# A change to a kernel

A Trainium2 kernel in Tile. Each change is traced through the code before it is run; then its result is given, and at the end why.

## The inputs

From the reference program:

~~~python
D_MODEL = 2048
BATCH = 1
SEQ = 512
DEPTH = 1
CONV_WIDTH = D_MODEL // 2
CONV_KERNEL = 31
ATTN_WIDTH = D_MODEL - CONV_WIDTH
N_HEADS = 16
HEAD_DIM = ATTN_WIDTH // N_HEADS
MIX_WIDTH = CONV_WIDTH + ATTN_WIDTH
DILATED_PATTERNS = ((128, 1), (512, 4), (2048, 16))
SPLITS = (CONV_WIDTH, CONV_WIDTH, CONV_WIDTH, ATTN_WIDTH, ATTN_WIDTH, ATTN_WIDTH, ATTN_WIDTH)
IN_WIDTH = sum(SPLITS)
SPLIT_POINTS = tuple(int(i) for i in np.cumsum(SPLITS)[:-1])
RMS_EPS = 1e-6
LN_EPS = 1e-5
MASK_VALUE = -1e30
kernel_name = "hybrid_conformer_conv_dilated_attn"
_drawn_inputs = setup_inputs
def setup_inputs(seed: int = 0) -> dict:
    key = jax.random.key(seed)
    ks = jax.random.split(key, 13)
    f32 = jnp.float32
    nrm = lambda k, shape, scale: jax.random.normal(k, shape, f32) * scale
    return {
        "x": nrm(ks[0], (BATCH, SEQ, D_MODEL), 1.0),
        "norm_g": 1.0 + nrm(ks[1], (DEPTH, D_MODEL), 0.02),
        "w_in": nrm(ks[2], (DEPTH, D_MODEL, IN_WIDTH), D_MODEL ** -0.5),
        "conv_w": nrm(ks[3], (DEPTH, CONV_KERNEL, CONV_WIDTH), CONV_KERNEL ** -0.5),
        "conv_b": nrm(ks[4], (DEPTH, CONV_WIDTH), 0.01),
        "conv_norm_g": 1.0 + nrm(ks[5], (DEPTH, CONV_WIDTH), 0.02),
        "conv_norm_b": nrm(ks[6], (DEPTH, CONV_WIDTH), 0.01),
        "conv_pw_w": nrm(ks[7], (DEPTH, CONV_WIDTH, CONV_WIDTH), CONV_WIDTH ** -0.5),
        "conv_pw_b": nrm(ks[8], (DEPTH, CONV_WIDTH), 0.01),
        "q_norm_g": 1.0 + nrm(ks[9], (DEPTH, HEAD_DIM), 0.02),
        "k_norm_g": 1.0 + nrm(ks[10], (DEPTH, HEAD_DIM), 0.02),
        "w_out": nrm(ks[11], (DEPTH, MIX_WIDTH, D_MODEL), MIX_WIDTH ** -0.5),
    }
def setup_inputs(seed=0):
    import zlib
    import numpy as np
    out = dict(_drawn_inputs(seed))
    spreads = {}
    factors = {'norm_g': 6.809,
     'conv_b': 36.335,
     'conv_norm_g': 33.959,
     'conv_norm_b': 64.0,
     'conv_pw_b': 52.396,
     'q_norm_g': 8.0,
     'k_norm_g': 8.0}
    for name, (base, spread) in spreads.items():
        noise = np.random.default_rng([zlib.crc32(name.encode()), seed]).standard_normal(out[name].shape)
        drawn = base * np.exp(spread * noise) if base else spread * noise
        out[name] = jnp.asarray(drawn.astype(out[name].dtype))
    for name, factor in factors.items():
        out[name] = (out[name] * factor).astype(out[name].dtype)
    return out
~~~

## The kernel

This version passes the check below. Parts that the changes do not touch are left out, as marked.

~~~python
import math
from contextlib import ExitStack
import numpy as np
import concourse.bass as bass
import concourse.tile as tile
from concourse import mybir
from concourse._compat import with_exitstack
F32 = mybir.dt.float32
R32 = mybir.dt.float32r
F16 = mybir.dt.float16
BF16 = mybir.dt.bfloat16
I32 = mybir.dt.int32
AF = mybir.ActivationFunctionType
OP = mybir.AluOpType
AX = mybir.AxisListType
P = 128
S = 512
D = 2048
C = 1024
KC = D // P
NT = S // P
TAPS = 31
DH = 64
# ... lines 24 to 26 left out
SLOTS = 35
LP = 4
H = S // 2
WARM = 9
KU = 4
PERIOD = {0: 32, 1: 32}
PHASE = 2
START = 180
NORM_FROM = 37
PACE = 1230
RMS_EPS = 1e-6
LN_EPS = 1e-5
QK_SHIFT = 10
P_SHIFT = 14
V_SHIFT = 13
G_SHIFT = 8
# ... lines 43 to 49 stand in the diff
SUM_FROM = 58
SUM_STEP = 10
PACE_2 = 1480
MEASURE = 12
IN_W1 = [g for g in GROUPS if g[0] in ("vg", "q", "k", "v", "ag", "bg")]
def count_table():
    d = 384 + np.arange(P)[:, None] - np.arange(S)[None, :]
    n = np.zeros(d.shape)
    for window, step in ((128, 1), (512, 4), (2048, 16)):
        n += (d >= 0) & (d <= window) & (d % step == 0)
    return np.where(n > 0, np.log(np.maximum(n, 1.0)), -1e30).astype(np.float32)
class Weighed:
    def __init__(self, engine):
        self.engine, self.load = engine, 0.0
    def __getattr__(self, name):
        def call(out, src, *args, **kw):
            n = max(math.prod(a.shape[1:]) for a in (out, src) if hasattr(a, "shape"))
            self.load += (START if n >= H else START // 2) + n * 25 // 24
            return getattr(self.engine, name)(out, src, *args, **kw)
        return call
@with_exitstack
def layer(ctx: ExitStack, tc: tile.TileContext, xt, w1, w2, w3, g_in, conv_w, conv_b,
          ln_g, ln_b, pw_b, q_g, k_g, table, out):
    nc = tc.nc
    A, G, T = nc.scalar, nc.gpsimd, nc.tensor
    V = Weighed(nc.vector)
    pool = lambda name, bufs, **kw: ctx.enter_context(tc.tile_pool(name=name, bufs=bufs, **kw))
    PS = bass.MemoryType.PSUM
    const = pool("const", 1)
    raw_pool = pool("raw", RING)
    part_pool = pool("parts", PARTS)
    slots = pool("slots", SLOTS)
    tmp = pool("tmp", 4)
    small = pool("small", 4)
    wide = pool("wide", 8)
    att = pool("att", 4)
# ... lines 86 to 88 left out
    def slot(name):
        return slots.tile([P, S], F32, name=name, tag="slot")
    def wide_tile(name, shape, dt):
        return wide.tile(shape, dt, name=name, tag="wide")
    def temp(name, dt=F32, shape=None):
        return tmp.tile(shape or [P, S], dt, name=name, tag="tmp")
    def col(name, **kw):
        return small.tile([P, 1], F32, name=name, **kw)
    calendar = {}
    clock = [-1]
    def after(n, fn):
        calendar.setdefault(clock[0] + max(n, 1), []).append(fn)
# ... lines 101 to 106 left out
    A.activation(small.tile([P, 1], F32, name="warm", bufs=1), ones[:, 0:1], AF.Copy)
# ... lines 108 to 123 left out
    G.iota(jp, pattern=[[1, P]], base=0, channel_multiplier=-1)
    ident = const.tile([P, P], F16, name="ident")
    V.tensor_scalar(ident, jp, 0.0, None, op0=OP.is_equal)
    def load_consts():
        for t, src in ((cw, conv_w), (cb, conv_b), (lng, ln_g), (lnb, ln_b), (pwb, pw_b), (tab, table)):
            nc.sync.dma_start(t, src)
        for t, src in ((qg, q_g), (kg, k_g)):
# ... lines 131 to 137 left out
        G.tensor_tensor(ap, ap, half.to_broadcast(list(ap.shape)), op=OP.pow)
    def pow2_floor(ap):
        V.tensor_scalar(ap.bitcast(I32), ap.bitcast(I32), 0x7F800000, None, op0=OP.bitwise_and)
    def score_consts():
        V.tensor_mul(gp, qg, kg)
        V.tensor_reduce(gmax, gp, axis=AX.X, op=OP.max, apply_absolute_value=True)
# ... lines 144 to 146 left out
        V.tensor_scalar(gp, gp, ginv, None, op0=OP.mult)
        f = 2.0 ** (-2 * QK_SHIFT) * DH ** -0.5
        V.tensor_scalar(sc, gmax, f, None, op0=OP.mult)
        V.tensor_scalar(nsc, gmax, -f, None, op0=OP.mult)
        V.tensor_scalar(tab, tab, ginv, 1.0 / f, op0=OP.mult, op1=OP.mult)
    junk = const.tile([P, KU * S], mybir.dt.uint8, name="junk")
    def row_squares(src, acc, n, scale=1.0):
        with nc.allow_low_precision(reason="a bound"):
            A.activation(junk[:, :n], src, AF.Square, scale=scale, accum_out=acc)
    def bound(name, sums, done, top=TOP):
        bufs = 8 if name == "w" else 1
        scale = small.tile([P, 1], F32, name=f"{name}s", bufs=bufs)
        inv = small.tile([P, 1], F32, name=f"{name}i", bufs=bufs)
        n = sums.shape[-1]
        def sum_up():
            ps = s_ps.tile([P, S], F32, name="ps_s")
            T.matmul(ps[:, 0:n], ones16, sums, start=True, stop=True)
            V.tensor_reduce(scale, ps[:, 0:n], axis=AX.X, op=OP.add)
            G.tensor_scalar(scale, scale, 1e-30, 2.0 ** (-2 * top), op0=OP.max, op1=OP.mult)
            rsqrt(scale)
        def finish():
            pow2_floor(scale)
            V.reciprocal(inv, scale)
            done(scale, inv)
        after(2, sum_up)
        after(4, finish)
    gs = const.tile([P, KC], F32, name="gs")
    xinv = const.tile([P, 1], F32, name="xinv")
    def x_consts():
        gsq = small.tile([P, 1], BF16, name="gsq", bufs=1)
        row_squares(gcol, gsq, KC)
        def done(scale, inv):
            V.tensor_scalar(gs, gcol, scale, None, op0=OP.mult)
            V.tensor_copy(xinv, inv)
        after(2, lambda: bound("g", gsq, done, G_SHIFT))
    scales = {}
    def u_consts():
        usq = small.tile([P, 2], BF16, name="usq", bufs=1)
        row_squares(lng, usq[:, 0:1], 8, scale=33.0 * 2 ** 0.5)
        row_squares(lnb, usq[:, 1:2], 8, scale=2 ** 0.5)
        after(2, lambda: bound("u", usq, lambda s, i: scales.update(u=(s, i))))
    units = []
    for kind, g in GROUPS:
# ... lines 190 to 196 stand in the diff
    for i, un in enumerate(units):
        of_group.setdefault(un[3:], []).append(i)
    n_exact = FIRST * KC // KU
    n_plain = of_group["wa", 0][0]
    raw, parts, sums, to_measure, wscale = {}, {}, {}, {}, {}
    def load(i, cuts=(0, KU)):
        if i < len(units):
            w, g, p = units[i][:3]
            raw[i] = raw_pool.tile([P, KU, S], F32, name="wf")
            for a, b in zip(cuts, cuts[1:]):
                load_part(i, a, b)
    def load_part(i, a, b):
        w, g, p = units[i][:3]
        nc.sync.dma_start(raw[i][:, a:b, :], w[g, :, p * KU + a:p * KU + b, :])
    def measure(i):
        if n_exact <= i < len(units):
            group = units[i][3:]
            mine = of_group[group]
            j = mine.index(i)
            if group not in sums:
                sums[group] = small.tile([P, len(mine)], BF16, name="wsum")
                to_measure[group] = len(mine)
            row_squares(raw[i].rearrange("p k n -> p (k n)"), sums[group][:, j:j + 1], KU * S)
            to_measure[group] -= 1
            if not to_measure[group]:
                after(4, lambda: bound("w", sums.pop(group), lambda s, v: wscale.update({group: (s, v)}),
                                       TOP - (group[0] == "wa" or group in SEVEN)))
    def exact_hi(n):
        i, k = divmod(n, KU)
        wt = parts[i, k] = part_pool.tile([P, 2, S], R32, name="wr", tag="part")
        A.activation(wt[:, 0], raw[i][:, k], AF.Copy)
    def exact_lo(n):
        i, k = divmod(n, KU)
        wt = parts[i, k]
        V.tensor_tensor(wt[:, 1], raw[i][:, k], wt[:, 0].bitcast(F32), op=OP.subtract)
        if k == KU - 1:
            raw.pop(i)
            load(i + RING)
            after(max(6, 32 - 3 * i - 5 * (8 - RING)), lambda: measure(i + RING))
    def split_hi(i):
        if i < n_plain:
            parts[i] = [part_pool.tile([P, KU, S], F16, name=n, tag="part") for n in ("wh", "wl")]
            A.activation(parts[i][0], raw[i], AF.Copy, scale=wscale[units[i][3:]][0])
    def of_next(i):
        return units[min(i + 4, len(units) - 1)][3:]
# ... lines 242 to 247 left out
    def split16(src, scale, name):
        t = slots.tile([P, 2, S], F16, name=name, tag="slot")
        A.activation(t[:, 0, :], src, AF.Copy, scale=scale)
        after(1, lambda: V.scalar_tensor_tensor(t[:, 1, :], src, scale, t[:, 0, :], op0=OP.mult, op1=OP.subtract))
        return t[:, 0, :], t[:, 1, :]
# ... lines 253 to 266 left out
            h, l = (slots.tile([P, S], R32, name=n, tag="slot") for n in ("hh", "hl"))
        g = gcol[:, k:k + 1]
        A.activation(h, x, AF.Copy, scale=g)
        V.scalar_tensor_tensor(l, x, g, h.bitcast(F32), op0=OP.mult, op1=OP.subtract)
# ... lines 271 to 286 left out
    def sum_x(j):
        k = j + 4 * (j // 4)
        (b11, b12), (b21, b22) = ((t[:, :H], t[:, H:]) for t in (xn.pop(k), xn.pop(k + 4)))
        t12, t34 = temp("xs"), temp("xs")
        t1, t2, t3, t4 = t12[:, :H], t12[:, H:], t34[:, :H], t34[:, H:]
# ... lines 292 to 298 left out
        both = lambda t: t.rearrange("p (n t) -> p n t", n=2)
# ... lines 300 to 327 left out
    def tri(ps, a, b, first, last, more=False):
# ... lines 329 to 375 left out
        A.activation(t, ps, AF.Silu, scale=evac_scale(group))
# ... lines 377 to 382 left out
    def norm_qk(store, z, sq, n, to):
        ss = small.tile([P, 8], F32, name="ss")
        got = {}
# ... lines 386 to 390 left out
        def scale():
# ... lines 392 to 413 left out
        A.activation(sq, ps, AF.Square, scale=r)
# ... lines 415 to 433 left out
    def conv():
# ... lines 435 to 461 left out
        mean = s_ps.tile([P, S], F32, name="ps_s")
# ... lines 463 to 465 left out
        A.activation(mean_sb, mean, AF.Copy, scale=1.0 / C)
        acc = None
        yield 2
        acc2 = slot("lnacc2")
        squares = []
        for i in range(8):
            V.tensor_sub(cv[i], cv[i], mean_sb)
            if len(squares) > 1:
                V.tensor_add(acc2, acc2, squares.pop(0))
            if i == 0:
                A.activation(acc2, cv[i], AF.Square)
            else:
                squares.append(temp("lnsq"))
                A.activation(squares[-1], cv[i], AF.Square)
            yield 1 + i % 2
        while squares:
            yield 1
            V.tensor_add(acc2, acc2, squares.pop(0))
# ... lines 484 to 486 left out
        c = small.tile([P, NT], F32, name="lncol")
        row = temp("lnrow")
        for _ in token_rsqrt(acc2, C, LN_EPS, c, row):
            yield 2
        yield 2
        for i in range(8 + 2):
            if i < 8:
                V.tensor_mul(cv[i], cv[i], row)
            if 1 <= i < 8 + 1:
                A.activation(cv[i - 1], cv[i - 1], AF.Silu, scale=lng[:, i - 1:i], bias=lnb[:, i - 1:i])
            yield 1
# ... lines 498 to 528 stand in the diff
        b21, b22 = (y[below][:, f:f + H] for f in (0, H))
        t12, t34 = slot("ysum"), slot("ysum")
        t1, t2, t3, t4 = t12[:, :H], t12[:, H:], t34[:, :H], t34[:, H:]
        V.tensor_sub(t1, b11, b12)
        V.tensor_sub(t3, b12, b22)
        def rest():
            V.tensor_add(t2, b22, t1)
# ... lines 536 to 573 stand in the diff
            y = bg.pop(i)
            V.scalar_tensor_tensor(y, ob.pop(i), oscale[i // 4], y, op0=OP.mult, op1=OP.mult)
            put_y(f"b{i // 4}", i % 4, y)
    def two_heads(pair):
        hf, p4 = divmod(pair, 4)
        halves = (slice(0, DH), slice(DH, P))
        st = [small.tile([P, 4 * NT], F32, name=f"st{a}") for a in range(2)]
        top, neg, total, root = ([t[:, j * NT:(j + 1) * NT] for t in st] for j in range(4))
        x = [att.tile([P, ALL], F32, name="sx", tag="att") for _ in range(2)]
        got = {}
        def scores(tiles):
            ps = {}
            for group in tiles:
                for a in range(2):
                    bank = s_ps.tile([P, S], F32, name="ps_s")
                    for n, i in enumerate(group):
# ... lines 590 to 592 left out
            for i in order:
                w = WIDTH[i]
                for n, (q, k) in enumerate(((0, 0), (0, 1), (1, 0))):
                    for a, rows in enumerate(halves):
                        T.matmul(ps[i, a], qk["q", hf][p4 // 2][rows, p4 % 2, q, i * P:w],
                                 qk["k", hf][p4 // 2][rows, p4 % 2, k, :w], start=n == 0, stop=n == 2)
            for i in order:
                w = WIDTH[i]
                for a in range(2):
                    V.tensor_tensor_reduce(x[a][:, FROM[i]:FROM[i] + w], ps[i, a], tab[:, S - w:], scale=1.0, scalar=-3e38,
                                           op0=OP.add, op1=OP.max, accum_out=top[a][:, i:i + 1])
        def shift(a):
            V.tensor_scalar(neg[a], top[a], nsc, None, op0=OP.mult)
        def exps(a, i):
            xi = x[a][:, FROM[i]:FROM[i] + WIDTH[i]]
            A.activation(xi, xi, AF.Exp, scale=sc, bias=neg[a][:, i:i + 1], accum_out=total[a][:, i:i + 1])
        def roots(a):
            V.tensor_scalar(total[a], total[a], 2.0 ** -P_SHIFT, None, op0=OP.mult)
            V.reciprocal(root[a], total[a])
        def high(a, i):
            if i == 0:
                got["p", a] = att.tile([P, 2 * ALL], F16, name="hl", tag="att")
            xi = x[a][:, FROM[i]:FROM[i] + WIDTH[i]]
            hi, r = got["p", a][:, FROM[i]:FROM[i] + WIDTH[i]], root[a][:, i:i + 1]
            A.activation(hi, xi, AF.Copy, scale=r)
# ... lines 618 to 621 left out
        def turn(a):
            got["t", a] = att.tile([P, 2 * ALL // P, P], F16, name="pt", tag="att")
            nc.sync.dma_start(got["t", a], got["p", a], transpose=True)
        def values():
            got["o"] = po = s_ps.tile([P, S], F32, name="ps_o", tag="ps_s")
# ... lines 627 to 641 left out
        plan = [(0, lambda: scores(((3,),))), (3, lambda: scores(((0, 2), (1,))))]
# ... lines 643 to 650 left out
    def end_pair(pair):
        for fn in to_come.pop(pair, ()):
            fn()
    def attention(hf):
        start = max(clock[0] + 28, max(at_pair.values(), default=0) + PERIOD[0])
        start += (PHASE - start) % 8
        for p4 in range(4):
            at_pair[4 * hf + p4] = start + p4 * PERIOD[hf]
            def begin(pair=4 * hf + p4):
                end_pair(pair - 1)
                plan, values, put = two_heads(pair)
                to_come[pair] = values, put
                for n, fn in plan:
# ... lines 664 to 668 left out
            after(at_pair[4 * hf + p4] - clock[0], begin)
    def evac(group, m, ps):
        kind, g = group
        i = 4 * g + m
        if kind == "vg":
            evac_vg(g, m, ps)
        elif kind == "bg":
            evac_gate(bg, group, m, ps)
            after(1, lambda: gate_o(i))
        elif kind == "ag":
            evac_gate(ag, group, m, ps)
        elif kind in "qk":
            evac_qk(g, m, ps, kind == "k")
        elif kind == "v":
            evac_v(g, m, ps)
        elif kind == "pw":
            t = temp("ya")
            V.tensor_scalar(t, ps, evac_scale(group), pwb[:, i:i + 1], op0=OP.mult, op1=OP.add)
            y = ag.pop(i)
            def gate():
                V.tensor_mul(y, y, t)
                put_y("a", i, y)
            after(1, gate)
        elif kind == "wb":
            r = res[i // 2][:, i % 2]
            V.scalar_tensor_tensor(r, ps, evac_scale(group), r, op0=OP.mult, op1=OP.add)
# ... lines 695 to 704 stand in the diff
    def run_conv():
        pace = PACE_2 if 0 < min(at_pair.values(), default=0) <= clock[0] else PACE
        V.load = min(max(V.load - pace, -pace), 4 * pace)
        wait[0] -= 1
        while (V.load < 0 or wait[1]) and wait[0] <= 0:
            n = next(convolution, 1)
            if n:
                wait[0] = n
    banks = {}
    def exact_matmuls(n):
        s, second = divmod(n, 2)
        i, kk = divmod(s, KU)
        k = s % KC
        group = units[i][3:]
# ... lines 719 to 722 left out
        for m, a, b in terms[6 * second:][:6]:
            if k == 0 and a == b == 0:
                banks[group, m] = lin_ps.tile([P, S], F32, name="ps_l")
            T.matmul(banks[group, m], wt[:, a, m * P:(m + 1) * P], xk[b], start=k == 0 and a == b == 0,
                     stop=k == KC - 1 and a == 1)
            if k == KC - 1 and a == 1:
                evac(group, m, banks.pop((group, m)))
    def slot_matmuls(i, m, half_i):
        kind, g = group = units[i][3:]
        first_u, last_u = i == of_group[group][0], i == of_group[group][-1]
        if first_u and half_i == 0:
            banks[group, m] = lin_ps.tile([P, S], F32, name="ps_l")
        ps = banks[group, m]
        ms = slice(m * P, (m + 1) * P)
        wh, wl = parts[i]
        for kk in range(2):
            wk = 2 * half_i + kk
            k = units[i][2] * KU + wk
            act = (u16 if kind == "pw" else y16 if kind in OUT_K else x16)[k]
            first, last = first_u and half_i == kk == 0, last_u and half_i == kk == 1
            if kind in ("q", "k", "v"):
                tri(ps, (act[0][:, ms], act[1][:, ms]), (wh[:, wk, :], wl[:, wk, :]), first, last)
            else:
# ... lines 746 to 756 stand in the diff
            return []
# ... lines 758 to 770 stand in the diff
                x, to = SUMS[name[:2]]
                nc.gpsimd.dma_start(block(to + c), block(x + c), accum_op=OP.add)
        done = split[g]
# ... lines 774 to 792 stand in the diff
            if i + RING < len(units):
                load(i + RING)
                after(9, lambda: measure(i + RING))
        def plain_hi():
            if not plain_w:
                plain_w.extend(att.tile([P, KU, S], F16, name=n, tag="att") for n in ("wh", "wl"))
            A.activation(plain_w[0], raw[of[0]], AF.Copy, scale=wscale["wa", g][0])
        def plain_lo():
            V.scalar_tensor_tensor(plain_w[1], raw[of[0]], wscale["wa", g][0], plain_w[0], op0=OP.mult, op1=OP.subtract)
            free(of[0])
# ... lines 803 to 815 stand in the diff
    def both_scales(g):
        if g not in negative:
            e = evac_scale(("wa", g))
# ... lines 819 to 824 stand in the diff
        bank = lambda pool, name: pool.tile([P, 2, H], F32, name=name, tag=name)
        ps, got = {}, {}
        r = {f"{a + 1}{b + 1}": res[2 * g + a][:, :, b * H:(b + 1) * H] for a in range(2) for b in range(2)}
        k3 = units[of_group["wa", g][0]][2] * KU
        LAST_3 = ((0, 0, H), (1, 0, P), (1, P, H))
        banks_of = {"p1": (("a11", "b11"),), "u": (("a22", "t4"),), "x": (("a12", "b21"),), "p7": (("s3", "t3"),),
                    "p6": (("s2", "t2"),), "p5": (("s1", "t1"),), "z": (("s4", "b22"),)}
# ... lines 832 to 838 stand in the diff
                ps[name] = [pool.tile([P, 2, H], F32, name=tag, tag=tag) for _ in range(3 if (g, name) == (3, "z") else 1)]
            if len(ps[name]) == 1:
                return ((ps[name][0][:, m], slice(0, H)),)
# ... lines 842 to 848 stand in the diff
                    if isinstance(what, tuple):
                        t, ys = wparts[g, what[0]], tparts[what[1], k]
                        ws = [t[:, j, k, m * P:(m + 1) * P] for j in range(2)]
                    else:
                        a, b = (int(c) - 1 for c in what)
                        ws = [t[:, k, a * H + m * P:a * H + (m + 1) * P] for t in plain_w]
                        ys = [t[:, b * H:(b + 1) * H] for t in y16[k3 + k]]
                    tri(to, ws, [t[:, tokens] for t in ys], first and n == k == 0,
                        last_ and n == len(banks_of[name]) - 1 and k == rows - 1)
        def into(block, name, scale=e):
            V.scalar_tensor_tensor(r[block], ps[name][0], scale, r[block], op0=OP.mult, op1=OP.add)
        def add(block, t, op=OP.add):
            V.tensor_tensor(r[block], r[block], t, op=op)
        def store(block, m=slice(0, 2), f=0, to=H, queue=nc.sync):
            a, b = (int(c) - 1 for c in block)
            queue.dma_start(rows_of(out, 2 * g + a)[:, m, b * H + f:b * H + to], r[block][:, m, f:to])
        def alone():
            s = got["s"] = temp("p1", shape=[P, 2, H])
            A.activation(s, ps["p1"][0], AF.Copy, scale=e)
        def less(t, name, minus):
            V.scalar_tensor_tensor(t, ps[name][0], e, minus, op0=OP.mult, op1=OP.subtract)
        def both():
            q = got["s"]
            less(q, "p6", q)
            h = temp("p67", shape=[P, 2, H])
            V.scalar_tensor_tensor(h, ps["p7"][0], e, q, op0=OP.mult, op1=OP.add)
            add("12", q, OP.subtract)
            for block in ("22", "21"):
                add(block, h)
                if g == 0 or block == "21":
                    store(block)
        def end(m, f, to, queue=nc.sync):
            for t, tokens in spot("z", m):
                if tokens.start == f and tokens.stop == to:
                    o = r["12"][:, m, tokens]
                    V.scalar_tensor_tensor(o, t, e, o, op0=OP.mult, op1=OP.add)
            store("12", slice(m, m + 1), f, to, queue)
        def final():
            into("12", "z")
            store("12")
        if g == 0:
            plan = [(2, alone), (4, lambda: into("22", "v")), (6, lambda: add("11", got["s"])), (12, lambda: into("21", "u")),
                    (14, lambda: (into("11", "x"), store("11"))), (16, lambda: into("22", "p5", ne)),
                    (17, lambda: into("12", "p5")), (20, both)]
            order = (("p1", 0), ("v", 0), ("z", 0), ("u", 0), ("x", 0), ("u", 1), ("x", 1), ("p5", 0), ("p7", 0), ("p6", 0), ("z", 1))
# ... lines 894 to 911 stand in the diff
    IN_PLACE = {"s1": "a21", "s2": "a11", "s3": "a21", "s4": "a12"}
    ORDER = (("A", "a11", "b11"), ("C", "a12", "b21"), ("B", "s1", "t1"), ("A", "s2", "t2"), ("D", "a22", "t4"),
             ("A", "s3", "t3"), ("B", "s4", "b22"))
    def input_products(i0):
        kind, g = group = units[i0][3:]
        by_token = kind in ("q", "k", "v")
        weights, bank, got, done, free = {}, {}, {}, set(), set()
        e = {}
        def block(name, pair):
            b = IN_PLACE.get(name, name)
            return raw[i0 + 2 * pair + (b[2] == "2")][:, :, H * (b[1] == "2"):][:, :, :H]
        def add(name, pair):
            if name == "s3":
                V.tensor_tensor(block("a21", pair), block("a11", pair), block("a22", pair), op=OP.subtract)
            else:
                x, to = IN_SUMS[name]
                nc.gpsimd.dma_start(block(to, pair), block(x, pair), accum_op=OP.add)
        def hi(name, pair):
            t = weights[name, pair] = part_pool.tile([P, 2, KU, H], F16, name="ws", tag="part")
            A.activation(t[:, 0], block(name, pair), AF.Copy, scale=wscale[group][0])
        def lo(name, pair):
            t = weights[name, pair]
            V.scalar_tensor_tensor(t[:, 1], block(name, pair), wscale[group][0], t[:, 0], op0=OP.mult, op1=OP.subtract)
            done.add((name, pair))
            for j in range(4):
                mine = ("s4", "a22") if j % 2 else ("s2", "s3")
                if all((n, j // 2) in done for n in mine) and all(m in free for m in range(j)) and j not in free:
                    free.add(j)
                    raw.pop(i0 + j)
                    load(i0 + j + RING)
                    after(MEASURE + (0, -1, 2, 3)[j], lambda j=j: measure(i0 + j + RING))
        def x_part(name, pair, k):
# ... lines 944 to 947 left out
            f = H * (name[2] == "2")
            return [t[:, f:f + H] for t in x16[8 * pair + 4 * (name[1] == "2") + k]]
        def product(n, pair, m):
            to, w, x = ORDER[n]
            if to not in bank:
                bank[to] = lin_ps.tile([P, 2, H], F32, name="ps_l", tag="ps_l")
            ps, ms = bank[to][:, m], slice(m * P, (m + 1) * P)
            opens = n == [o[0] for o in ORDER].index(to)
            for k in range(KU):
                t, xs = weights[w, pair], x_part(x, pair, k)
                first, last_ = opens and pair == m == k == 0, pair == m == 1 and k == KU - 1
                if by_token:
                    tri(ps, [x[:, ms] for x in xs], (t[:, 0, k], t[:, 1, k]), first, last_, not opens)
                else:
                    tri(ps, [t[:, j, k, ms] for j in range(2)], xs, first, last_, not opens)
# ... lines 963 to 971 left out
        def copy(to, name, by="p"):
            got[to] = slot("cb")
            A.activation(got[to], flat(name), AF.Copy, scale=e[by])
        def joint(to, name, other, by="p"):
# ... lines 976 to 978 left out
        def fourth():
            p5 = got.pop("p5")
# ... lines 981 to 983 left out
        def out(name):
# ... lines 985 to 1000 left out
            elif kind == "v":
# ... lines 1002 to 1004 left out
                src = t.rearrange("p (m h d) -> p m h d", m=2, d=DH)
# ... lines 1006 to 1016 left out
        plan = [(2, scales_of), (4, lambda: copy("p1", "A")), (8, lambda: joint("11", "C", "p1")),
# ... lines 1018 to 1026 left out
        for n, (_, name, _) in enumerate(ORDER):
            for pair in range(2):
                at = 4 * n + 2 * pair - 5
                plan += [(at, lambda name=name, pair=pair: hi(name, pair)), (at + 1, lambda name=name, pair=pair: lo(name, pair))]
                for m in range(2):
                    def matmuls(n=n, pair=pair, m=m):
                        product(n, pair, m)
                    plan.append((4 * n + 2 * pair + m, matmuls))
        return plan
    u_part, halves = {}, {}
    for i in range(4):
        raw[i] = raw_pool.tile([P, KU, S], F32, name="wf")
# ... lines 1039 to 1055 left out
    def startup(n):
        s, second = divmod(n, 2)
        todo = []
        if not second:
            if s + 3 < KU * n_exact:
                todo += [lambda: exact_hi(s + 3), lambda: exact_lo(s + 3)]
            if s + 2 < KC:
                todo.append(lambda: split_x(s + 2))
# ... lines 1064 to 1069 left out
                after(SUM_FROM + SUM_STEP * j // 2, lambda j=j: sum_x(j))
            g = token_rsqrt(xacc, D, RMS_EPS, rstd, rrow)
            for m in (32, 33, 36):
                after(m, lambda: next(g, None))
            for m, fn in ((21, x_consts), (40, score_consts), (37, u_consts)):
                after(m, fn)
            after(8 * n_exact - 4, lambda: split_hi(n_exact))
            after(8 * n_exact - 3, lambda: split_lo(n_exact))
        return todo
# ... lines 1079 to 1084 stand in the diff
            if i == of_group[group][0]:
                plan = ahead.pop(i) + later
                later = []
                n_next = i + 4
                if units[n_next][3:] in SEVEN:
                    ahead[n_next] = input_products(n_next)
                    plan += [(n + 28, fn) for n, fn in ahead[n_next] if n < 0]
                else:
                    plan = [(24, lambda: split_hi(n_next)), (25, lambda: split_lo(n_next))] + plan
                for n in range(28):
# ... lines 1095 to 1097 left out
                    first = [fn for k, fn in plan if k == n]
# ... lines 1099 to 1105 left out
                later = [(n - 28, fn) for n, fn in plan if n >= 28]
                if units[n_next][3:] not in SEVEN:
# ... lines 1108 to 1110 left out
                if kind == "k":
# ... lines 1112 to 1116 left out
        else:
            order = [(m, hf) for m in range(4) for hf in range(2)]
            extra = [[] for _ in range(8)]
            if i == n_plain - 1:
                for n, fn in seven_parts(0):
                    if n < 0:
                        extra[n].append(fn)
            if i + 1 < len(units) and units[i + 1][3:] in SEVEN:
                ahead[i + 1] = input_products(i + 1)
                for n, fn in ahead[i + 1]:
                    if n < 0:
                        extra[n].append(fn)
            else:
                extra[0].append(lambda: split_hi(i + 1))
                extra[2].append(lambda: split_lo(i + 1))
            if i + 1 < len(units) and units[i + 1][3] == "wb":
                for m in range(2):
                    extra[4 * m].append(lambda m=m: fetch_res(2 * units[i + 1][4] + m))
        if kind == "pw":
            need = KU * units[i][2] + KU - 1
            while need not in u16:
                next(convolution)
        for n, (m, hf) in enumerate(order):
# ... lines 1140 to 1142 left out
            due = due_now()
            for fn in extra[n] + due if exact else due + extra[n]:
                fn()
            run_conv()
            done = exact_matmuls(clock[0]) if exact else slot_matmuls(i, m, hf)
            if done:
                done()
        if kind == "k" and i == of_group[group][-1]:
            attention(g)
    for g in range(4):
# ... lines 1153 to 1160 stand in the diff
                if k == n:
                    fn()
    for fn in last:
        fn()
    assert not calendar
_INS = ["xt", "w1", "w2", "w3", "g_in", "conv_w", "conv_b", "ln_g", "ln_b", "pw_b", "q_g", "k_g", "table"]
def kernel(x, norm_g, w_in, conv_w, conv_b, conv_norm_g, conv_norm_b, conv_pw_w, conv_pw_b,
           q_norm_g, k_norm_g, w_out):
    import concourse.bacc as bacc
    from concourse.bass_utils import run_bass_kernel_spmd
# ... lines 1171 to 1175 left out
    lo, hi = slice(0, S), slice(S, C)
    order = []
    for g in range(4):
        a, b = slice(256 * g, 256 * g + P), slice(256 * g + P, 256 * g + 256)
        order.append(np.concatenate([glu[:, a], val[:, a], glu[:, b], val[:, b]], axis=1))
    of = {"q": q, "k": k, "v": v, "ag": a_gate, "bg": b_gate}
    order += [of[kind][:, (lo, hi)[g]] for kind, g in IN_W1 if kind != "vg"]
    tiled = lambda ws: c(np.stack([w.reshape(-1, P, S).transpose(1, 0, 2) for w in ws]))
    halves = lambda w, n: [w[:, i * S:(i + 1) * S] for i in range(n)]
    arrays = {
# ... lines 1186 to 1188 left out
        "w3": tiled(halves(np.asarray(w_out)[0], 4)),
# ... lines 1190 to 1200 left out
    args = [nc.dram_tensor(f"{n}_dram", arrays[n].shape, F32, kind="ExternalInput").ap() for n in _INS]
    args.append(nc.dram_tensor("out_dram", (D, S), F32, kind="ExternalOutput").ap())
# ... lines 1203 to 1206 left out
~~~

## The check

Each version is built for the chip and then run in the instruction-level simulator with its race detector on. The run must end, and the outputs must be finite and agree with the reference within bounds. A version can fail by a data race, a semaphore race, a deadlock, NaN or inf, wrong values, a read of memory that it has not written, or a refusal by the build. The simulator fills memory that was never written with NaN and refuses most reads of bytes that still belong to an earlier tile. Tile gives a tile its slot at its first write; tiles of one tag take their slots in the order in which the code first writes them, while other ready work may be reordered; a deadlock over slots is found when the kernel is built.

## Change 1, to the kernel above

~~~diff
--- before.py
+++ after.py
@@ -43,7 +43,8 @@
 TOP = 15
 GROUPS = [("vg", 0), ("vg", 1), ("vg", 2), ("vg", 3), ("q", 0), ("k", 0), ("v", 0), ("bg", 0), ("q", 1), ("k", 1), ("v", 1),
           ("ag", 0), ("ag", 1), ("bg", 1), ("pw", 0), ("pw", 1)]
-GROUPS += [(kind, g) for kind in ("wb", "wa") for g in range(4)]
+JOINED = (2, 3)
+GROUPS += [("wb", g) for g in range(4) if g not in JOINED] + [("wa", g) for g in range(4)]
 OUT_K = {"wb": (2,), "wa": (3, 0, 1)}
 SEVEN = (("vg", 3), ("q", 0), ("v", 0))
 LAST_SEVEN = SEVEN[-1]
@@ -190,7 +191,7 @@
         if kind == "pw":
             units += [(w2, g, p, kind, g) for p in range(8 // KU)]
         elif kind in OUT_K:
-            units += [(w3, g, p, kind, g) for p in OUT_K[kind]]
+            units += [(w3, g, p, kind, g) for p in OUT_K[kind] + (2,) * (kind == "wa" and g in JOINED)]
         else:
             units += [(w1, IN_W1.index((kind, g)), p, kind, g) for p in range(KC // KU)]
     of_group = {}
@@ -498,31 +499,27 @@
             if i >= 2:
                 u16[i - 2] = split16(cv.pop(i - 2), scales["u"][0], "u16")
             yield 1
-    ob, ysum = {}, {}
+    ob, ysum = {}, []
     yf = {"a": {}, "b0": {}, "b1": {}}
     y16 = {}
     WIDTH = [P * (i + 1) for i in range(NT)]
     FROM = [sum(WIDTH[:i]) for i in range(NT)]
     ALL = sum(WIDTH)
     def put_y(part, i, y):
-        whole, n, at = ("b0", 4, i) if part == "b0" else ("ab", 12, i + 8 * (part == "b1"))
-        if whole not in ysum:
-            ysum[whole] = small.tile([P, n], BF16, name=f"ysum{whole}", bufs=1)
-        row_squares(y, ysum[whole][:, at:at + 1], S)
+        at = i + {"b0": 0, "a": 4, "b1": 12}[part]
+        if not ysum:
+            ysum.append(small.tile([P, 16], BF16, name="ysum", bufs=1))
+        row_squares(y, ysum[0][:, at:at + 1], S)
         yf[part][i] = y
-        if part == "b0" and len(yf[part]) == n:
-            def done(s, v):
-                scales["yb0"] = (s, v)
-                for k in range(n):
-                    after(1 + 2 * k, lambda k=k: y16.update({k + 8: split16(yf["b0"].pop(k), s, "y16")}))
-            after(2, lambda: bound("yb0", ysum[whole], done))
+        if part == "b0" and len(yf[part]) == 4:
+            after(2, lambda: bound("yb0", ysum[0][:, :4], lambda s, v: scales.update(yb0=(s, v)), TOP - 1))
         elif part != "b0":
             if part == "a" and i >= 4:
                 after(1, lambda: y_sums("", yf["a"], i - 4, i))
             if part == "b1" and i >= 2:
                 after(1, lambda: y_sums("c", yf["b1"], i - 2, i))
-            if len(yf["a"]) + len(yf["b1"]) == n:
-                after(2, lambda: bound("yab", ysum[whole], y_parts, TOP - 1))
+            if len(yf["a"]) + len(yf["b1"]) == 12:
+                after(2, lambda: bound("yab", ysum[0], y_parts, TOP - 1))
     yt, tparts = {}, {}
     def y_sums(c, y, k, below):
         b11, b12 = (y[k][:, f:f + H] for f in (0, H))
@@ -536,38 +533,52 @@
             V.tensor_sub(t4, b21, t2)
         after(1, rest)
         for name, t in (("b11", b11), ("b21", b21), ("b22", b22), ("t1", t1), ("t2", t2), ("t3", t3), ("t4", t4)):
-            yt[name + c, k] = t
+            if name[0] == "t" or not c:
+                yt[name + c, k] = t
+    place = {}
+    def block(name, k, s):
+        with_ = {"b11": "t4", "b21": "t1", "t3": "t2", "t4c": "t3c", "t2c": "t1c", "t4d": "t3d", "t2d": "t1d"}.get(name)
+        if name == "b22":
+            if k % 2 == 0:
+                place["b22", k // 2] = slots.tile([P, 2, 2, H], F16, name="y16", tag="slot")
+            t = place["b22", k // 2][:, k % 2]
+        elif with_:
+            place[with_, k] = slots.tile([P, 2, 2, H], F16, name="y16", tag="slot")
+            t = place[with_, k][:, 0]
+        else:
+            t = place[name, k][:, 1]
+        src = yt.pop((name, k))
+        tparts[name, k] = (t[:, 0], t[:, 1])
+        A.activation(t[:, 0], src, AF.Copy, scale=s)
+        after(1, lambda: V.scalar_tensor_tensor(t[:, 1], src, s, t[:, 0], op0=OP.mult, op1=OP.subtract))
+    def plain(part, k, s):
+        t = slots.tile([P, 2, S], F16, name="y16", tag="slot")
+        src = yf[part][k]
+        if part == "b1":
+            yf[part].pop(k)
+        c, at = ("c", 12) if part == "b1" else ("d", 8)
+        y16[at + k] = (t[:, 0], t[:, 1])
+        for b, f in ((1, 0), (2, H)):
+            if k >= 2 or b == 1:
+                tparts[f"b{k // 2 + 1}{b}{c}", k % 2] = (t[:, 0, f:f + H], t[:, 1, f:f + H])
+        A.activation(t[:, 0], src, AF.Copy, scale=s)
+        after(1, lambda: V.scalar_tensor_tensor(t[:, 1], src, s, t[:, 0], op0=OP.mult, op1=OP.subtract))
+    def b0_parts():
+        y = yf["b0"]
+        s = scales["yb0"][0]
+        for k in range(4):
+            after(2 * k, lambda k=k: plain("b0", k, s))
+        for k in range(2):
+            after(6 + 3 * k, lambda k=k: y_sums("d", y, k, k + 2))
+        for n, name in enumerate(("t4d", "t3d", "t2d", "t1d")):
+            for k in range(2):
+                after(12 + 2 * (2 * n + k), lambda name=name, k=k: block(name, k, s))
     def y_parts(s, v):
         scales["yab"] = (s, v)
-        place = {}
-        def block(name, k):
-            with_ = {"b11": "t4", "b21": "t1", "t3": "t2", "t4c": "t3c", "t2c": "t1c"}.get(name)
-            if name == "b22":
-                if k % 2 == 0:
-                    place["b22", k // 2] = slots.tile([P, 2, 2, H], F16, name="y16", tag="slot")
-                t = place["b22", k // 2][:, k % 2]
-            elif with_:
-                place[with_, k] = slots.tile([P, 2, 2, H], F16, name="y16", tag="slot")
-                t = place[with_, k][:, 0]
-            else:
-                t = place[name, k][:, 1]
-            src = yt.pop((name, k))
-            tparts[name, k] = (t[:, 0], t[:, 1])
-            A.activation(t[:, 0], src, AF.Copy, scale=s)
-            after(1, lambda: V.scalar_tensor_tensor(t[:, 1], src, s, t[:, 0], op0=OP.mult, op1=OP.subtract))
-        def plain(k):
-            t = slots.tile([P, 2, S], F16, name="y16", tag="slot")
-            src = yf["b1"].pop(k)
-            y16[12 + k] = (t[:, 0], t[:, 1])
-            for b, f in ((1, 0), (2, H)):
-                if k >= 2 or b == 1:
-                    tparts[f"b{k // 2 + 1}{b}c", k % 2] = (t[:, 0, f:f + H], t[:, 1, f:f + H])
-            A.activation(t[:, 0], src, AF.Copy, scale=s)
-            after(1, lambda: V.scalar_tensor_tensor(t[:, 1], src, s, t[:, 0], op0=OP.mult, op1=OP.subtract))
-        n = 1
+        n = 0
         for name in ("b11", None, "t4", "b21", "t1", "t3", "t2", "b22", "t4c", "t3c", "t2c", "t1c"):
             for k in range(2 if name and name[-1] == "c" else 4):
-                after(n, lambda name=name, k=k: block(name, k) if name else plain(k))
+                after(1 + n * 3 // 4, lambda name=name, k=k: block(name, k, s) if name else plain("b1", k, s))
                 n += 1
     def gate_o(i):
         if i in ob and i in bg:
@@ -695,10 +706,7 @@
     res = {}
     rows_of = lambda t, j: t[2 * j * P:2 * (j + 1) * P].rearrange("(m p) t -> p m t", p=P)
     def fetch_res(j):
-        if j < 6:
-            res[j] = wide_tile("res", [P, 2, S], F32)
-        else:
-            res[j] = att.tile([P, 2, S], F32, name="res", tag="att")
+        res[j] = wide_tile("res", [P, 2, S], F32)
         nc.sync.dma_start(res[j], rows_of(xt, j))
     convolution = conv()
     wait = [0, False]
@@ -746,11 +754,11 @@
                 tri(ps, (wh[:, wk, ms], wl[:, wk, ms]), act, first, last)
         if last_u and half_i == 1:
             return lambda: evac(group, m, banks.pop((group, m)))
-    LENGTH = (22, 21, 21, 21)
+    LENGTH = [22] + [28 if g in JOINED else 21 for g in range(1, 4)]
     BEGIN = [8 * n_plain + sum(LENGTH[:g]) for g in range(5)]
     SUMS = {"s3": ("a11", "a21"), "s2": ("a21", "a22"), "s4": ("a22", "a12")}
     PLACE = {"s1": "a11", "s3": "a21", "s2": "a22", "s4": "a12"}
-    wparts, plain_w, last, negative = {}, [], [], {}
+    wparts, plain_w, last, negative, joined_scale = {}, [], [], {}, {}
     split = [set() for _ in range(4)]
     def seven_parts(g):
         if g == 4:
@@ -758,13 +766,16 @@
         of = of_group["wa", g]
         def block(name):
             b = PLACE.get(name[:2] if name[0] == "s" else "", name[:3])
-            t = raw[of[0]][:, 2 * (b[2] == "2"):][:, :2] if name[-1] == "c" else raw[of[1 if b[2] == "1" else 2]]
+            if name[-1] in "cd":
+                t = raw[of[0 if name[-1] == "c" else 3]][:, 2 * (b[2] == "2"):][:, :2]
+            else:
+                t = raw[of[1 if b[2] == "1" else 2]]
             return t[:, :, H * (b[1] == "2"):][:, :, :H]
         def add(name):
             c = name[2:]
             if name[:2] == "s1":
                 V.tensor_tensor(block("a11" + c), block("a22" + c), block("a11" + c), op=OP.subtract)
-            elif c and g == 2:
+            elif c == "c" and g == 2:
                 x, to = SUMS[name[:2]]
                 V.tensor_tensor(block(to + c), block(to + c), block(x + c), op=OP.add)
             else:
@@ -774,19 +785,25 @@
         def hi(name):
             if name[-1] == "c":
                 t = slots.tile([P, 2, 2, H], F16, name="wsc", tag="slot")
+            elif name[-1] == "d":
+                t = att.tile([P, 2, 2, H], F16, name="wsd", tag="att")
             else:
                 t = part_pool.tile([P, 2, KU, H], F16, name="ws", tag="part")
             wparts[g, name] = t
-            A.activation(t[:, 0], block(name), AF.Copy, scale=wscale["wa", g][0])
+            A.activation(t[:, 0], block(name), AF.Copy, scale=scale_of(name))
+        def scale_of(name):
+            return joined_scale[g] if name[-1] == "d" else wscale["wa", g][0]
         def lo(name):
             t = wparts[g, name]
-            V.scalar_tensor_tensor(t[:, 1], block(name), wscale["wa", g][0], t[:, 0], op0=OP.mult, op1=OP.subtract)
+            V.scalar_tensor_tensor(t[:, 1], block(name), scale_of(name), t[:, 0], op0=OP.mult, op1=OP.subtract)
             done.add(name)
+            if done >= {"s1d", "s2d", "s3d", "s4d"} and g in JOINED and of[3] in raw:
+                free(of[3])
             if done >= {"s1", "s3"} and of[1] in raw:
                 free(of[1])
             if done >= {"s2", "s4"} and of[2] in raw:
                 free(of[2])
-            if done >= {"s1c", "s2c", "s3c", "s4c"}:
+            if done >= {"s1c", "s2c", "s3c", "s4c"} and of[0] in raw:
                 free(of[0])
         def free(i):
             raw.pop(i)
@@ -803,13 +820,17 @@
         if g == 0:
             adds = [(3, "s1", add), (4, "s4", add), (-2, "s2", add), (-8, "s3", add)]
             begin = {"a11": -6, "a22": -4, "a12": 0, "s1": 5, "s3": 8, "s2": 12, "s4": 16}
+        elif g in JOINED:
+            adds = [(n + d, name + c, add) for name, n in (("s1", 8), ("s4", 2), ("s2", -2), ("s3", -16))
+                    for d, c in enumerate(("", "c", "d"))]
+            begin = {"a11": -8, "a22": -4, "a12": -1, "s3": 4, "s2": 8, "s1": 11, "s4": 15}
         else:
             adds = [(5, "s1", add), (6, "s1c", add), (-1, "s4", add), (0, "s4c", add), (-3, "s2", add), (-2, "s2c", add),
                     (-16, "s3", add), (-15, "s3c", add)]
             begin = {"a11": -6, "a22": -4, "a12": -2, "s3": 0, "s2": 4, "s1": 7, "s4": 10}
         plan = []
         for name, n in begin.items():
-            for c, d in (("", 0), ("c", 1)) if g else (("", 0),):
+            for d, c in enumerate(("", "c", "d")[:1 + (g > 0) + (g in JOINED)]):
                 plan += [(n + d, name + c, hi), (n + d + 1, name + c, lo)]
         plan = [(n, lambda name=name, fn=fn: fn(name)) for n, name, fn in plan + adds]
         return plan if g else [(-8, plain_hi), (-6, plain_lo)] + plan
@@ -819,6 +840,10 @@
             ne = small.tile([P, 1], F32, name="nesc")
             G.tensor_scalar(ne, e, -1.0, None, op0=OP.mult)
             negative[g] = e, ne
+            if g in JOINED:
+                t = joined_scale[g] = small.tile([P, 1], F32, name="wjs", bufs=2)
+                G.tensor_tensor(t, wscale["wa", g][0], scales["yab"][0], op=OP.mult)
+                G.tensor_tensor(t, t, scales["yb0"][1], op=OP.mult)
         return negative[g]
     def seven_products(g):
         e, ne = both_scales(g)
@@ -832,7 +857,8 @@
         if g == 0:
             banks_of.update(v=("22",), z=("12", ("s4", "b22")), u=("21", ("a22", "t4")), x=("11", ("a12", "b21")))
         else:
-            banks_of = {name: ((w, b), (w + "c", b + "c")) for name, ((w, b),) in banks_of.items()}
+            banks_of = {name: tuple((w + c, b + c) for c in ("", "c", "d")[:2 + (g in JOINED)])
+                        for name, ((w, b),) in banks_of.items()}
         def spot(name, m):
             if name not in ps:
                 pool, tag = (s_ps, "ps_s") if name in ("x", "z") + ("p6",) * (g > 0) else (lin_ps, "ps_l")
@@ -842,7 +868,7 @@
             return tuple((t[:, 0, :to - f], slice(f, to)) for t, (mt, f, to) in zip(ps[name], LAST_3) if mt == m)
         def product(name, n, m):
             what = banks_of[name][n]
-            rows = 2 if what[0][-1] == "c" else KU
+            rows = 2 if what[0][-1] in "cd" else KU
             for to, tokens in spot(name, m):
                 first, last_ = (m == 0, m == 1) if len(ps[name]) == 1 else (True, True)
                 for k in range(rows):
@@ -894,18 +920,20 @@
             plan += [(2 * n + m, lambda name=name, k=k, m=m: product(name, k, m)) for n, (name, k) in enumerate(order)
                      for m in range(2)]
         else:
-            plan = [(3, alone), (6, lambda: into("21", "u")), (7, lambda: add("11", got["s"])),
-                    (9, lambda: (into("11", "x"), store("11"))), (15, both), (18, lambda: (into("22", "p5", ne), store("22"))),
-                    (18, lambda: into("12", "p5"))]
+            w = LENGTH[g] // 7
+            plan = [(w, alone), (2 * w, lambda: into("21", "u")), (2 * w + 1, lambda: add("11", got["s"])),
+                    (3 * w, lambda: (into("11", "x"), store("11"))), (5 * w, both),
+                    (6 * w, lambda: (into("22", "p5", ne), store("22"))), (6 * w, lambda: into("12", "p5"))]
             for n, name in enumerate(("p1", "u", "x", "p7", "p6", "p5", "z")):
                 if (g, name) != (3, "z"):
-                    plan += [(3 * n + at, lambda name=name, k=k, m=m: product(name, k, m))
-                             for at, k, m in ((0, 0, 0), (1, 0, 1), (2, 1, 0), (2, 1, 1))]
+                    plan += [(w * n + at, lambda name=name, k=k, m=m: product(name, k, m))
+                             for at, k, m in ((0, 0, 0), (1, 0, 1), (2, 1, 0), (2, 1, 1), (3, 2, 0), (3, 2, 1))[:2 * w - 2]]
         if g < 3:
             calendar.setdefault(BEGIN[g + 1], []).append(final)
             return plan
-        plan += [(n, lambda k=k, m=m: product("z", k, m)) for n, k, m in ((18, 0, 0), (19, 1, 0), (19, 0, 1), (20, 1, 1))]
-        plan += [(20, lambda: end(0, 0, H))]
+        plan += [(6 * w + n, lambda k=k, m=m: product("z", k, m))
+                 for n, k, m in ((0, 0, 0), (1, 1, 0), (1, 2, 0), (2, 0, 1), (3, 1, 1), (3, 2, 1))]
+        plan += [(6 * w + 3, lambda: end(0, 0, H))]
         last.extend([lambda: end(1, 0, P), lambda: end(1, P, H, nc.scalar)])
         return plan
     IN_SUMS = {"s1": ("a22", "a21"), "s2": ("a21", "a11"), "s4": ("a11", "a12")}
@@ -1079,6 +1107,7 @@
     ahead, later = {}, []
     def due_now():
         return [fn for n in sorted(n for n in calendar if n <= clock[0]) for fn in calendar.pop(n)]
+    calendar.setdefault(8 * of_group["pw", 0][0] + 6, []).append(b0_parts)
     for i in range(n_plain):
         kind, g = group = units[i][3:]
         if group in SEVEN:
@@ -1153,8 +1182,11 @@
         plan = seven_parts(g) + [(n + LENGTH[g], fn) for n, fn in seven_parts(g + 1)] + seven_products(g)
         for n in range(LENGTH[g]):
             clock[0] = BEGIN[g] + n
-            if n == 15 and g < 3:
+            if n == (15, 7, 12, -1)[g]:
                 both_scales(g + 1)
+            if n == 0 and g + 2 in JOINED:
+                for m in range(2):
+                    fetch_res(2 * (g + 2) + m)
             for fn in calendar.pop(clock[0], []):
                 fn()
             for k, fn in plan:
~~~

### Trace

1. The hunks, in order.
   - `GROUPS` drops wb 2 and 3, and wa 2 and 3 gain a fourth unit (`OUT_K` block 2).
   - `ysum` becomes one [P,16] BF16 tile, and yb0 uses TOP-1.
   - `block`, `plain` and `b0_parts` make "d" parts of b0 in tag `slot`.
   - `y_parts` runs at a pace of 3/4.
   - `fetch_res` uses tag `wide` for all j.
   - `LENGTH` becomes (22, 21, 28, 28).
   - "d" weights `wsd` go to tag `att`, with a scale `wjs`.
   - The frees, the adds and `banks_of` are extended, and the product plan is restated by w.
   - `both_scales` and `fetch_res` are called at new steps.

2. Unit numbers. vg has 16 units, the ten other input groups have 40, pw has 4 and wb has 2, so `n_plain` is 62. wa0 is 62-64, wa1 65-67, wa2 68-71, wa3 72-75. pw0 starts at step 448, the products at 496.

3. Is `joined_scale` the right factor? `wscale*yab/yb0` times activations scaled by yb0 gives wscale·yab, the scale that `e` undoes. The yab bound sums all 16 columns and yb0 the first 4, so the weights do not grow. The yb0 bound reads `ysum[0][:, :4]`, which b0's four `row_squares` wrote.

4. Is wscale ready for `both_scales(2)` at g=1, n=7? RING is not printed. vg3 and q0 are consecutive members of `SEVEN`, and q0 must be measured before its `hi` at 23. With RING 7, q0's last unit would be loaded at 16 and measured at 27, so RING is at least 8. With 8, unit 71 is loaded when unit 63 is freed (s1 and s3 of g=0, step 9), measured at 18 and has its scale at 26. That is n=4 of g=1, before 7. Unit 75 waits on 67 and 72-74 on 64-66. The latest, 65, is freed at n=12 of g=1, so the scale comes at 12+9+8=29, n=8 of g=2, before 12.

5. Are the in-place sums ordered? For the joined groups a22 has `hi`/`lo` at -4/-3, -3/-2 and -2/-1, and s2 adds at -2, -1 and 0. a12 ends its `lo` at 0, 1 and 2, and s4 adds at 2, 3 and 4. s1 adds at 8, 9 and 10 and its `hi` is at 11, 12 and 13. Every overwrite follows its last read in code, so Tile sees the dependency. `of[0] in raw` prevents a second free.

6. Tags `part` and `att`. With w=4, s1's `hi` at 11 meets a12 (last read 11), s3 and s2, so four parts live, as in the w=3 plan. For "d", s1d at 13 meets s3d and s2d only, and s4d at 17 meets s2d and s1d. Three `wsd` tiles fit in the four `att` slots. `plain_w` is last read early in g=0.

7. Products. With w=3 the slice `[:2*w-2]` keeps four entries, as before. With w=4 it keeps six, the third index being "d". `rows` is 2 for "d". b11d, b21d and b22d come from `plain`, t1d to t4d from `block`. All exist by step 481.

8. `wide`. res 4 and 5 are fetched at g=0 and res 6 and 7 at g=1, n=0, before `final` of g=0 reads res 0 and 1. That makes eight res tiles for eight slots. Whether another wide tile is still live is not printed; no fault is drawn from this.

9. Tag `slot`, 35 slots. Can the code's live set exceed it? First the d parts: `plain("b0", ...)` makes four `y16` tiles. `block` pairs t4d with t3d and t2d with t1d for k=0,1: four more. wb ends at 496, but tparts b11d, b21d and b22d are views of the four `y16` tiles, and the products of g=3 still read all of them. So eight slots are held to the end, where the old code held four `y16` tiles only until wb finished.

10. The live set when `y_parts` starts, about step 490 (b1's last tile comes after pair 7):
    - `yf["a"]`: eight gate tiles, if all of them are in `slot`.
    - `y_sums("")`: four calls with `t12, t34 = slot("ysum"), slot("ysum")`, eight.
    - b1: four tiles.
    - `y_sums("c")`: two calls, four.
    - The d parts: eight.

    The total is 32. The b0 sources and the d sums have been read by 481, and u16 by 479. The allocation of the a and b1 gates is in left-out lines. Eight f32 tiles of ag cannot stay in tmp (4) or att (4). Paired in `wide` they would need four slots until the end of `y_parts`, beside the six res that the old code fetched there. So `slot` is where they fit among the printed pools.

11. Running `y_parts`. b11 allocates four and its `lo` frees yf a 0-3. `plain` allocates four and frees b1. On this count the slots in use are 35 at most, at T+2, T+4 and T+5, and return to 32. Then b21, through `with_` = "t1", allocates four. Its sources, yf a 4-7, stay until b22 is converted. The count becomes 33, 34, 35, 36. The fourth tile needs a slot that a later t3, t2 or b22 conversion releases, and those come after it in the tag's order.

12. Does the old code stay within 35 on the same count? On that count its base is 24+4=28. After b21 it is 32, and t3 comes as wb's end releases the b0 `y16` tiles. So 35 sufficed there, and the persistent eight are what the change adds. One weakness: in the bg1 group, x16 (16), the conv tiles (8), ag (8) and b0 (4) would also make 36 in the passing code, so one of these families lives outside `slot`, at least in part. If that is ag, and all of it, the count at b21 in step 11 falls to 32 and fits.

13. Later load: 22 parts, eight d and at most four `wsc` make 34, within 35.

14. Weighing. Scales, sums, weights and products close. The count of `slot` at b21 in `y_parts` exceeds 35 on the printed lines, save for the unseen home of the gates. A cycle over slots is expected to be found at build, before any value is computed.

Verdict before the run: it deadlocks (chance of passing: 42 in 100).

### Result

The version deadlocked.

~~~text
DeadlockException: Deadlock detected!
Tile wf_7030 (needed by I-7031, InstDMACopy from kernel.py::211) is waiting for a slot of tag 'wf' (without tag= or offset=, a tile's tag is its name) of pool 'raw' (bufs=8); all of that tag's slots are held by wf_5943, wf_6039, wf_6199, wf_6321, wf_6425, wf_6516, wf_6693, wf_6787.
Tile y16_6936 (needed by I-6937, InstActivation from kernel.py::552) is waiting for a slot of tag 'slot' of pool 'slots' (bufs=35); all of that tag's slots are held by gate_5566, gate_5592, gate_5610, gate_5634, y16_6274, y16_6284, y16_6316, y16_6342, y16_6422, y16_6447, y16_6511, y16_6538, y16_6769, y16_6771, y16_6782, y16_6799, y16_6810, y16_6812, y16_6824, y16_6836, y16_6898, y16_6900, y16_6918, ysum_6209, ysum_6210, ysum_6526, ysum_6527, ysum_6553, ysum_6554, ysum_6579, ysum_6580, ysum_6614, ysum_6615, ysum_6706, ysum_6707.
If the tiles on a line above must be live at the same time, raise bufs= for their tag or give some of them another tag.
  line 1235, in kernel: with tile.TileContext(nc) as tc:
~~~

## Trying a fix

Step 11 of the trace found it. y16_6936 is the fourth b21 tile; its 35 holders are 4 gates, 12 ysum, 8 d tiles, 8 for b11 and b1, and 3 for b21. A repair must convert b22 first, so each b21 frees a gate.

~~~diff
--- before.py
+++ after.py
@@ -577,7 +577,7 @@
         scales["yab"] = (s, v)
         n = 0
-        for name in ("b11", None, "t4", "b21", "t1", "t3", "t2", "b22", "t4c", "t3c", "t2c", "t1c"):
+        for name in ("b11", None, "t4", "b22", "b21", "t1", "t3", "t2", "t4c", "t3c", "t2c", "t1c"):
             for k in range(2 if name and name[-1] == "c" else 4):
-                after(1 + n * 3 // 4, lambda name=name, k=k: block(name, k, s) if name else plain("b1", k, s))
+                after(1 + n * 2 // 3, lambda name=name, k=k: block(name, k, s) if name else plain("b1", k, s))
                 n += 1
     def gate_o(i):
~~~

From 32, b22 takes two slots; each b21 then reaches 35 and returns a gate, each t3 reaches 35 and returns its t34, and t2 lowers the count to 30. That fits with no margin. The 2/3 pace keeps t3 and t2 ahead of their products although they move back. A wait in part, att or raw, or a numerical fault in the d path, may have been hidden behind this one. Chance of passing: 66 in 100.

The patched version passed the check.

The run confirms that the reordered conversions fit in 35 slots and that no second fault was waiting; it was not on a chip. The patch cures the fault and keeps the change whole. It gives up the earlier places of b21, t1, t3 and t2, and leaves no spare slot. "A repair must convert b22 first" is too strong: fewer tiles in `slot` would serve too. The 2/3 pace was not tested alone, so its need is unproven.

## Why change 1 failed

Tiles of one tag are first written in code order, so a conversion that would release a slot cannot help if it must itself wait for a tile of the tag that is first written behind the blocked one. Work later in the code that writes only into tiles already placed can still release a slot: in the patch the `lo` of one b21 block stands behind the `hi` of the next. Before the change the b0 `y16` tiles were given up when wb finished. The change keeps them and the d blocks for the wa 2 and 3 products, which took away that room. The line for the `raw` pool likely follows, since its blocks are freed by work behind these parts.

On a chip. The build stops while the instructions are being ordered, so no program exists and nothing reaches a chip.

The trace in hindsight. The forecast was right. Steps 10 and 11 decided it, and the count at b21 holds. Step 6 has a slip: "a12 (last read 11), s3 and s2, so four parts live". The `part` tile of a12 is index 0, read at 8 and 9; reads up to 11 belong to its c and d tiles, so three are live. Step 8 has one too: `final` of g=0 works on block "12" alone, which lies in res 0. The last stores of res 1 are in `both`, at step 20, so in code order seven res tiles are live at that fetch, not eight. The home of the gates (steps 10 and 12) and RING (step 4) rested on left-out lines: the message puts four `gate` tiles in `slot` and gives `raw` 8 slots, so the doubt "If that is ag" falls for those four. "About step 490" remains an estimate.

To carry over. When a change makes tiles of a shared tag live to the end of the kernel, recount that tag at the later phase that allocates most. Check that the work that releases a slot for each new tile does not itself wait, directly or through other work, for that tile or for one first written later under the same tag.
